# A change to a kernel

A Trainium2 kernel in Tile. Each change is traced through the code before it is run; then its result is given, and at the end why.

## The inputs

From the reference program:

~~~python
D_MODEL = 2048
BATCH = 1
SEQ = 256
DEPTH = 1
DEC_BATCH = 8
DEC_SEQ = 8
PAST_LEN = 2048
PAGE_SIZE = 128
D_A = D_MODEL
D_B = D_MODEL
CONV_A_WIDTH = 3
CONV_B_WIDTH = 31
D_FF = ((8 * D_MODEL // 3 + 255) // 256) * 256
RMS_EPS = 1e-6
LN_EPS = 1e-5
IN_SPLITS = [D_A, 2 * D_A, 3 * D_A, 3 * D_A + D_B, 3 * D_A + 2 * D_B, 3 * D_A + 2 * D_B + D_MODEL]
N_IN = 3 * D_A + 2 * D_B + 2 * D_MODEL
kernel_name = "hybrid_shortconv_conformerconv_decode_step"
_drawn_inputs = setup_inputs
def setup_inputs(seed: int = 0) -> dict:
    key = jax.random.key(seed)
    ks = jax.random.split(key, 20)
    f32 = jnp.float32
    nrm = lambda k, shape, scale: jax.random.normal(k, shape, f32) * scale
    return {
        "x_prompt": nrm(ks[0], (BATCH, SEQ, D_MODEL), 1.0),
        "x_sample": nrm(ks[1], (DEC_BATCH, DEC_SEQ, D_MODEL), 1.0),
        "state_conv_a": nrm(ks[2], (DEPTH, DEC_BATCH, CONV_A_WIDTH - 1, D_A), 0.5),
        "state_conv_b": nrm(ks[3], (DEPTH, DEC_BATCH, CONV_B_WIDTH - 1, D_B), 0.5),
        "norm_mix_g": 1.0 + nrm(ks[4], (DEPTH, D_MODEL), 0.02),
        "w_in": nrm(ks[5], (DEPTH, D_MODEL, N_IN), D_MODEL ** -0.5),
        "conv_a_w": nrm(ks[6], (DEPTH, CONV_A_WIDTH, D_A), CONV_A_WIDTH ** -0.5),
        "w_out_a": nrm(ks[7], (DEPTH, D_A, D_MODEL), D_A ** -0.5),
        "conv_b_w": nrm(ks[8], (DEPTH, CONV_B_WIDTH, D_B), CONV_B_WIDTH ** -0.5),
        "conv_b_bias": nrm(ks[9], (DEPTH, D_B), 0.02),
        "ln_b_g": 1.0 + nrm(ks[10], (DEPTH, D_B), 0.02),
        "ln_b_b": nrm(ks[11], (DEPTH, D_B), 0.02),
        "w_out_b": nrm(ks[12], (DEPTH, D_B, D_MODEL), D_B ** -0.5),
        "w_o": nrm(ks[13], (DEPTH, D_MODEL, D_MODEL), D_MODEL ** -0.5),
        "norm_ffn_g": 1.0 + nrm(ks[14], (DEPTH, D_MODEL), 0.02),
        "w_gate": nrm(ks[15], (DEPTH, D_MODEL, D_FF), D_MODEL ** -0.5),
        "w_up": nrm(ks[16], (DEPTH, D_MODEL, D_FF), D_MODEL ** -0.5),
        "w_down": nrm(ks[17], (DEPTH, D_FF, D_MODEL), D_FF ** -0.5),
        "final_norm_g": 1.0 + nrm(ks[18], (D_MODEL,), 0.02),
    }
def setup_inputs(seed=0):
    import zlib
    import numpy as np
    out = dict(_drawn_inputs(seed))
    spreads = {}
    factors = {'conv_b_bias': 4.284,
     'ln_b_g': 7.909,
     'ln_b_b': 8.0,
     'norm_ffn_g': 4.273,
     'final_norm_g': 2.845}
    for name, (base, spread) in spreads.items():
        noise = np.random.default_rng([zlib.crc32(name.encode()), seed]).standard_normal(out[name].shape)
        drawn = base * np.exp(spread * noise) if base else spread * noise
        out[name] = __import__('jax').numpy.asarray(drawn.astype(out[name].dtype))
    for name, factor in factors.items():
        out[name] = (out[name] * factor).astype(out[name].dtype)
    return out
~~~

## The kernel

This version passes the check below.

~~~python
from contextlib import ExitStack
import concourse.bass as bass
import concourse.tile as tile
from concourse import mybir
from concourse.masks import make_identity
from concourse._compat import with_exitstack
F32 = mybir.dt.float32
F32R = mybir.dt.float32r
I32 = mybir.dt.int32
AF = mybir.ActivationFunctionType
ALU = mybir.AluOpType
PSUM = bass.MemoryType.PSUM
P = 128
D = 2048
NC = D // P
T = 320
TP = 256
SB, SS = 8, 8
TS = SB * SS
WA, WB = 3, 31
DFF = 5632
NF = DFF // P
RMS_EPS = 1e-6
LN_EPS = 1e-5
KP = 4
NB = 256
RAW_BUFS = 5
SPL_BUFS = 3
SLOTS = 100
DMA_AHEAD = 4
SPL_AHEAD = 2
@with_exitstack
def trunk_kernel(ctx: ExitStack, tc: tile.TileContext, a):
    nc = tc.nc
    ve, ac, te = nc.vector, nc.scalar, nc.tensor
    const = ctx.enter_context(tc.tile_pool(name="const", bufs=1))
    io = ctx.enter_context(tc.tile_pool(name="io", bufs=1))
    wp = ctx.enter_context(tc.tile_pool(name="wp", bufs=SPL_BUFS))
    cp = ctx.enter_context(tc.tile_pool(name="cp", bufs=SLOTS))
    sm = ctx.enter_context(tc.tile_pool(name="sm", bufs=1))
    ps_acc = ctx.enter_context(tc.tile_pool(name="ps_acc", bufs=6, space=PSUM))
    ps_t = ctx.enter_context(tc.tile_pool(name="ps_t", bufs=2, space=PSUM))
    uid = [0]
    def nm(s):
        uid[0] += 1
        return f"{s}_{uid[0]}"
    def slot(s, dt=F32, shape=(P, T)):
        return cp.tile(list(shape), dt, tag="c", name=nm(s))
    def rows3(s):
        pair = io.tile([P, 2, D], F32, tag="pair", name=nm(s))
        one = io.tile([P, D], F32, tag="one", name=nm(s))
        return pair, [pair[:, 0, :], pair[:, 1, :], one]
    def pst(s, shape=(P, 512)):
        return ps_t.tile(list(shape), F32, tag="t", name=nm(s))
    xs_v = a["x_sample"].rearrange("b t d -> (b t) d")
    blk = [(0, P), (P, P), (2 * P, TS)]
    HD = D // 2
    xpair, xt = rows3("xt")
    xpv = a["x_prompt"][0].rearrange("(i p) d -> p i d", p=P)
    def load_x(c0, c1, queues):
        hs = slice(c0 * P, c1 * P)
        queues[0].dma_start(out=xpair[:, :, hs], in_=xpv[:, :, hs])
        queues[1].dma_start(out=xt[2][:TS, hs], in_=xs_v[:, hs])
    sp, aq = nc.sync, nc.scalar
    nc.gpsimd.memset(xt[2][TS:P, :], 0.0)
    load_x(0, 2, (sp, aq))
    grow = const.tile([NC, P], F32, name="grow")
    aq.dma_start(out=grow, in_=a["norm_mix_g"].rearrange("o (c p) -> (o c) p", p=P))
    idle = slot("idle", F32R)
    ve.memset(idle.bitcast(F32), 0.0)
    o = pst("spin")
    for _ in range(10):
        first = te.matmul(o[:, :T], idle[:, 0:P], idle, start=True, stop=True, skip_group_check=True).ins
    ident = const.tile([P, P], F32, name="ident")
    make_identity(nc, ident)
    ones = const.tile([P, P], F32, name="ones")
    nc.gpsimd.memset(ones, 1.0)
    warm = const.tile([P, 1], F32, name="warm")
    ac.activation(out=warm, in_=ones[:, 0:1], func=AF.Sigmoid)
    gmix = const.tile([P, NC], F32, name="gmix")
    with tc.issue_after(first):
        pp = pst("pp")
        te.transpose(out=pp[:, 0:NC], in_=grow, identity=ident[:NC, :NC])
    gm = ve.tensor_copy(out=gmix, in_=pp[:, 0:NC]).ins
    prow = const.tile([P, 5, P], F32, name="prow")
    prm = const.tile([P, 5 * P], F32, name="prm")
    def load_params():
        with tc.issue_after(last_load[0].ins):
            fetch_params()
    def fetch_params():
        r0 = 16
        for n, rows in (("norm_ffn_g", 16), ("conv_b_bias", 16), ("ln_b_g", 16), ("ln_b_b", 16)):
            nc.sync.dma_start(out=prow[r0 : r0 + rows, 0, :], in_=a[n].rearrange("o (c p) -> (o c) p", p=P))
            r0 += rows
        nc.sync.dma_start(out=prow[0:16, 0, :], in_=a["final_norm_g"].rearrange("(c p) -> c p", p=P))
        nc.sync.dma_start(out=prow[80:128, 0, :], in_=a["conv_a_w"].rearrange("o j (c p) -> (o j c) p", p=P))
        cbv = a["conv_b_w"].rearrange("o j (c p) -> (o j c) p", p=P)
        nc.sync.dma_start(out=prow[:, 1:4, :], in_=cbv[0:384].rearrange("(t q) p -> q t p", q=P))
        nc.sync.dma_start(out=prow[0:112, 4, :], in_=cbv[384:496])
    def turn_params():
        pp = pst("pp")
        for t in range(4):
            te.transpose(out=pp[:, t * P : (t + 1) * P], in_=prow[:, t, :], identity=ident)
        ve.tensor_copy(out=prm[:, 0:512], in_=pp)
        pp = pst("pp")
        te.transpose(out=pp[:, 0:112], in_=prow[0:112, 4, :], identity=ident[:112, :112])
        ve.tensor_copy(out=prm[:, 512:624], in_=pp[:, 0:112])
    def col(i):
        return prm[:, i : i + 1]
    g_mix = lambda c: gmix[:, c : c + 1]
    g_fin = lambda c: col(c)
    g_ffn = lambda c: col(16 + c)
    b_cb = lambda c: col(32 + c)
    g_ln = lambda c: col(48 + c)
    b_ln = lambda c: col(64 + c)
    w_ca = lambda j, c: col(80 + j * 16 + c)
    w_cb = lambda j, c: col(128 + j * 16 + c)
    pieces = []
    units = []
    def unit(w, n0, k0, nk, acts, post, nj=2):
        u = {"post": post, "acts": acts, "nk": nk, "nj": nj, "pieces": []}
        for k in range(0, nk, KP):
            q = {"w": w, "n0": n0, "k0": k0 + k, "ka": k, "n": min(KP, nk - k), "nb": nj * P}
            u["pieces"].append(len(pieces))
            pieces.append(q)
        units.append(u)
    def group(specs):
        us = []
        for w, n0, acts, post in specs:
            us.append({"post": post, "acts": acts, "nk": NC, "nj": 2, "pieces": []})
            units.append(us[-1])
        for k in range(0, NC, KP):
            for u, (w, n0, _, _) in zip(us, specs):
                u["pieces"].append(len(pieces))
                pieces.append({"w": w, "n0": n0, "k0": k, "ka": k, "n": KP, "nb": NB})
        return us
    nload = [0]
    after_load = {}
    last_load = [None]
    nsplit = [0]
    def load_to(i):
        while nload[0] <= min(i, len(pieces) - 1):
            q = pieces[nload[0]]
            n, nb = q["n"], q["nb"]
            r = wp.tile([P, KP, NB], F32, tag="raw", bufs=RAW_BUFS, name=nm("raw"))
            step = 2 if nload[0] == 0 else n
            for k in range(0, n, step):
                r0 = (q["k0"] + k) * P
                last_load[0] = nc.sync.dma_start(
                    out=r[:, k : k + step, :nb],
                    in_=q["w"][r0 : r0 + step * P, q["n0"] : q["n0"] + nb].rearrange("(k p) n -> p k n", p=P),
                )
                if (nload[0], k) in after_load:
                    after_load[nload[0], k]()
            q["raw"] = r
            nload[0] += 1
    def split_to(i):
        while nsplit[0] <= min(i, len(pieces) - 1):
            q = pieces[nsplit[0]]
            load_to(nsplit[0])
            n, nb = q["n"], q["nb"]
            h = wp.tile([P, KP, NB], F32R, tag="whi", name=nm("whi"))
            l = wp.tile([P, KP, NB], F32R, tag="wlo", name=nm("wlo"))
            q["hi"], q["lo"] = h, l
            if nsplit[0]:
                split(q, 0, n)
            nsplit[0] += 1
    def split(q, k0, k1):
        ks, nb = slice(k0, k1), q["nb"]
        ac.copy(out=q["hi"][:, ks, :nb], in_=q["raw"][:, ks, :nb])
        ve.tensor_tensor(
            out=q["lo"][:, ks, :nb], in0=q["raw"][:, ks, :nb], in1=q["hi"][:, ks, :nb].bitcast(F32), op=ALU.subtract
        )
    late = []
    def flush_late():
        for f in late:
            f()
        late.clear()
    bg = []
    credit = [0.0]
    def pump(us):
        credit[0] = min(credit[0], 0.0) + us
        while bg and credit[0] > 0:
            c, f = bg.pop(0)
            f()
            credit[0] -= c
    def drain():
        pump(1e9)
        credit[0] = 0.0
    def begin(u):
        acc = [ps_acc.tile([P, 512], F32, tag="acc", name=nm("acc")) for _ in range(u["nj"])]
        hi, lo = u["acts"]()
        nk = u["nk"]
        def prod(q, k, j):
            kk = q["ka"] + k
            wh = q["hi"][:, k, j * P : (j + 1) * P]
            wl = q["lo"][:, k, j * P : (j + 1) * P]
            o = acc[j][:, :T]
            te.matmul(o, wh, hi[kk], start=(kk == 0), stop=False)
            te.matmul(o, wh, lo[kk], start=False, stop=False)
            return te.matmul(o, wl, hi[kk], start=False, stop=(kk == nk - 1)).ins
        return acc, prod
    last_mm = [first]
    def run_group(us, at):
        on = [begin(u) for u in us]
        for r in range(NC // KP):
            for m, u in enumerate(us):
                pi = u["pieces"][r]
                load_to(pi + DMA_AHEAD)
                acc, prod = on[m]
                for k in range(KP):
                    at(r, m, k)
                    if k == (2 if pi == 0 else 0):
                        with tc.issue_after(x_last["ac"]), tc.issue_after(x_last["ve"]):
                            split_to(pi + 1)
                    with tc.issue_after(last_mm[0]):
                        for j in range(2):
                            last = prod(pieces[pi], k, j)
                    last_mm[0] = last
                if r == NC // KP - 1:
                    u["post"](acc)
    def run(u, budget, pre=None, ahead=SPL_AHEAD):
        acc, prod = begin(u)
        for n, pi in enumerate(u["pieces"]):
            load_to(pi + DMA_AHEAD)
            if pre:
                pre(n)
            split_to(pi + ahead)
            q = pieces[pi]
            for k in range(q["n"]):
                for j in range(u["nj"]):
                    prod(q, k, j)
            if n == 0:
                flush_late()
            pump(budget)
        u["post"](acc)
    def hilo(val, s):
        h = slot(s + "h", F32R)
        l = slot(s + "l", F32R)
        ac.copy(out=h, in_=val)
        ve.tensor_tensor(out=l, in0=val, in1=h.bitcast(F32), op=ALU.subtract)
        return h, l
    def rsqrt(v, y, t, shape):
        s = tuple(slice(0, x) for x in shape)
        vv, yy, tt = v[s], y[s], t[s]
        ve.tensor_scalar(out=tt.bitcast(I32), in0=vv.bitcast(I32), scalar1=1, scalar2=None, op0=ALU.logical_shift_right)
        ve.tensor_scalar(
            out=yy.bitcast(I32), in0=tt.bitcast(I32), scalar1=-1.0, scalar2=float(0x5F3759DF), op0=ALU.mult, op1=ALU.add
        )
        for _ in range(3):
            ve.tensor_tensor(out=tt, in0=yy, in1=vv, op=ALU.mult)
            ve.scalar_tensor_tensor(out=tt, in0=tt, scalar=-0.5, in1=yy, op0=ALU.mult, op1=ALU.mult)
            ve.scalar_tensor_tensor(out=yy, in0=tt, scalar=1.5, in1=yy, op0=ALU.add, op1=ALU.mult)
    def csum(dst, src, c):
        if c == 0:
            ve.tensor_copy(out=dst, in_=src)
        else:
            ve.tensor_tensor(out=dst, in0=dst, in1=src, op=ALU.add)
    xs = tc.dram_tile([NC, P, T], F32, name="x_scratch")
    ss = sm.tile([P, 3], F32, name="ss")
    sq4 = sm.tile([P, 3, 4], F32, name="sq4")
    rst = sm.tile([P, 3], F32, name="rst")
    rtmp = sm.tile([P, 3], F32, name="rtmp")
    rb = sm.tile([P, T], F32, name="rb")
    xc = [None] * NC
    x_last = {}
    r_hi, r_lo = [None] * NC, [None] * NC
    h_hi, h_lo = [None] * NC, [None] * NC
    def x_chunk(c):
        px = pst("px")
        with tc.issue_after(last_mm[0]):
            for i, (t0, _) in enumerate(blk):
                last_mm[0] = te.transpose(
                    out=px[:, t0 : t0 + P], in_=xt[i][:, c * P : (c + 1) * P], identity=ident
                ).ins
        r_hi[c] = slot("rh", F32R)
        r_lo[c] = slot("rl", F32R)
        x_last["ac"] = ac.activation(out=r_hi[c], in_=px[:, :T], func=AF.Copy, scale=g_mix(c)).ins
        x_last["ve"] = ve.scalar_tensor_tensor(
            out=r_lo[c], in0=px[:, :T], scalar=g_mix(c), in1=r_hi[c].bitcast(F32), op0=ALU.mult, op1=ALU.subtract
        ).ins
        xc[c] = slot("xc")
        if c % 2:
            ve.tensor_copy(out=xc[c], in_=px[:, :T])
        else:
            ac.copy(out=xc[c], in_=px[:, :T])
    def x_squares(q):
        with tc.issue_after(x_last["ve"]), tc.issue_after(x_last["ac"]):
            for i in range(3):
                v = xt[i][:, q * 4 * P : (q + 1) * 4 * P]
                if i == 1:
                    ve.scalar_tensor_tensor(
                        out=v, in0=v, scalar=1.0, in1=v, op0=ALU.mult, op1=ALU.mult, accum_out=sq4[:, i, q : q + 1]
                    )
                else:
                    ac.activation(out=v, in_=v, func=AF.Square, accum_out=sq4[:, i, q : q + 1])
    def x_factor():
        ve.tensor_reduce(out=ss, in_=sq4, axis=mybir.AxisListType.X, op=ALU.add)
        ve.tensor_scalar(out=ss, in0=ss, scalar1=1.0 / D, scalar2=RMS_EPS, op0=ALU.mult, op1=ALU.add)
        rsqrt(ss, rst, rtmp, (P, 3))
        rps = pst("rps")
        for i, (t0, n) in enumerate(blk):
            dg = slot("dg", shape=(P, P))
            ve.tensor_scalar(out=dg[:n, :n], in0=ident[:n, :n], scalar1=rst[:n, i : i + 1], scalar2=None, op0=ALU.mult)
            te.matmul(rps[:, t0 : t0 + n], ones[:n, :], dg[:n, :n], start=(i == 0), stop=(i == 2), skip_group_check=True)
        ve.tensor_copy(out=rb, in_=rps[:, :T])
    def x_norm(c):
        with tc.issue_after(last_load[0].ins):
            nc.sync.dma_start(out=xs[c], in_=xc[c])
        hr = slot("hr")
        ve.scalar_tensor_tensor(out=hr, in0=xc[c], scalar=g_mix(c), in1=rb, op0=ALU.mult, op1=ALU.mult)
        h_hi[c], h_lo[c] = hilo(hr, "h")
    acts_r = lambda: (r_hi, r_lo)
    acts_h = lambda: (h_hi, h_lo)
    lnacc = sm.tile([P, T], F32, name="lnacc")
    mid = []
    def load_states(b):
        if not mid:
            mid.extend((io.tile([P, 2, D], F32, tag="pair", name=nm("win")), io.tile([P, D], F32, tag="one", name=nm("stb"))))
        sbv = a["state_conv_b"].rearrange("o b j d -> (o b j) d").rearrange("(i r) d -> r i d", i=2)
        with tc.issue_after(last_load[0].ins):
            nc.sync.dma_start(out=stb(b)[:120], in_=sbv[:, :, b * NB : (b + 1) * NB])
    def stb(b):
        return mid[1].rearrange("p (g i n) -> p g i n", g=4, i=2)[:, b % 4]
    def states_through():
        with tc.issue_after(last_load[0].ins):
            nc.sync.dma_start(out=a["new_b_s"][0, :, 0 : WB - 1 - SS, :], in_=a["state_conv_b"][0, :, SS : WB - 1, :])
    w_in = a["w_in"][0]
    O_B, O_C, O_V, O_GA, O_GB, O_SA, O_SB = (i * D for i in range(7))
    cb = [None] * NC
    sg = {}
    ex = [None] * NC
    def conv_b_tasks(c, up, st):
        tasks = []
        win = []
        def first():
            w = mid[0][:, c % 2, : (T // SS) * 40].rearrange("p (g k) -> p g k", k=40)
            win.append(w)
            nc.gpsimd.memset(w[:, 0:4, 0:32], 0.0)
            ub = up.rearrange("p (g t) -> p g t", t=SS)
            for i in range(5):
                g0 = 4 - i
                g1 = T // SS if i == 4 else TP // SS
                ac.copy(out=w[:, g0:g1, 8 * i : 8 * i + 8], in_=ub[:, 0 : g1 - g0, :])
            ac.copy(out=w[:, TP // SS :, 2:32], in_=st)
            cb[c] = slot("cb")
            ac.activation(out=cb[c], in_=up, func=AF.Identity, scale=w_cb(WB - 1, c), bias=b_cb(c))
        def tap(j):
            o = cb[c].rearrange("p (g t) -> p g t", t=SS)
            ve.scalar_tensor_tensor(out=o, in0=win[0][:, :, j + 2 : j + 10], scalar=w_cb(j, c), in1=o, op0=ALU.mult, op1=ALU.add)
        tasks.append((0.1, first))
        for j in range(WB - 2, -1, -1):
            tasks.append((0.42, lambda j=j: tap(j)))
        tasks.append((0.4, lambda: csum(lnacc, cb[c], c)))
        return tasks
    def post_gb(b, raw):
        def f(acc):
            if 1 < b < NC // 2 - 2:
                load_states(b + 2)
            if b == 4:
                load_state_a()
            for j in range(2):
                s = slot("sg")
                if raw:
                    ve.tensor_tensor(out=s, in0=acc[j][:, :T], in1=rb, op=ALU.mult)
                    ac.activation(out=s, in_=s, func=AF.Sigmoid)
                else:
                    ac.activation(out=s, in_=acc[j][:, :T], func=AF.Sigmoid)
                sg[2 * b + j] = s
        return f
    def turn_state_b(c):
        pt = pst("sT")
        for i in range(2):
            te.transpose(
                out=pt[:, i * 120 : (i + 1) * 120], in_=stb(c // 2)[:120, i, (c % 2) * P : (c % 2 + 1) * P], identity=ident[:120, :120]
            )
        ex[c] = slot("ext", shape=(P, SB, WB - 1))
        ac.copy(out=ex[c], in_=pt[:, 0:240].rearrange("p (b j) -> p b j", b=SB))
    def post_ga(b, raw):
        def f(acc):
            if b == 0:
                turn_params()
            uo = slot("uo", shape=(WB - 1 + TS, NB))
            for j in range(2):
                c = 2 * b + j
                turn_state_b(c)
                up = slot("up")
                ve.tensor_tensor(out=up, in0=acc[j][:, :T], in1=sg.pop(c), op=ALU.mult)
                if raw:
                    ve.tensor_tensor(out=up, in0=up, in1=rb, op=ALU.mult)
                pt = pst("uT")
                te.transpose(out=pt[: WB - 1 + TS, 0:P], in_=up[:, TP - (WB - 1) : T], identity=ident)
                ac.copy(out=uo[:, j * P : (j + 1) * P], in_=pt[: WB - 1 + TS, 0:P])
                bg.extend(conv_b_tasks(c, up, ex[c]))
            cs = slice(b * NB, (b + 1) * NB)
            nc.sync.dma_start(out=a["new_b_p"][0, 0, :, cs], in_=uo[: WB - 1])
            nc.sync.dma_start(out=a["new_b_s"][0, :, WB - 1 - SS : WB - 1, cs], in_=uo[WB - 1 :])
        return f
    csb = {}
    cva = {}
    sta = {}
    sar = []
    cvg = [None]
    a_hi, a_lo = [None] * NC, [None] * NC
    SR = SB * (WA - 1)
    VG = 7
    def load_state_a():
        for h in range(2):
            rows = slot("sar", shape=(P, P))
            for c in range(NC // 2):
                nc.sync.dma_start(
                    out=rows[c * SR : (c + 1) * SR, :],
                    in_=a["state_conv_a"].rearrange("o b j d -> (o b j) d")[:, (h * NC // 2 + c) * P : (h * NC // 2 + c + 1) * P],
                )
            sar.append(rows)
    def turn_state_a():
        t = slot("sta", shape=(P, NC * SR))
        pt = pst("aT")
        for h in range(2):
            te.transpose(out=pt[:, h * P : (h + 1) * P], in_=sar[h], identity=ident)
        ac.copy(out=t, in_=pt[:, 0 : NC * SR])
        sta[0] = t
    def rows_a(c0, n):
        w = 2 * (SB + 1)
        pt = pst("vT")
        te.transpose(out=pt[: w * n, 0:P], in_=cvg[0], identity=ident)
        vo = slot("vo", shape=(w * VG, P))
        ac.copy(out=vo[: w * n, :], in_=pt[: w * n, 0:P])
        cs = slice(c0 * P, (c0 + n) * P)
        nc.sync.dma_start(out=a["new_a_p"][0, 0, :, cs].rearrange("j (c p) -> j c p", p=P), in_=vo[: 2 * n])
        nc.sync.dma_start(
            out=a["new_a_s"][0, :, :, cs].rearrange("b j (c p) -> (b j) c p", p=P), in_=vo[2 * n : w * n]
        )
    def post_c(b):
        def f(acc):
            if b == 0:
                turn_state_a()
            for j in range(2):
                s = slot("cs")
                ac.copy(out=s, in_=acc[j][:, :T])
                csb[2 * b + j] = s
        return f
    def post_v(b):
        def f(acc):
            for j in range(2):
                c = 2 * b + j
                cvp = slot("cvp")
                cve = slot("cve", shape=(P, SB, WA - 1 + SS))
                ac.copy(out=cve[:, :, 0 : WA - 1], in_=sta[0][:, c * SR : (c + 1) * SR].rearrange("p (b j) -> p b j", b=SB))
                ve.tensor_tensor(out=cvp, in0=acc[j][:, :T], in1=csb.pop(c), op=ALU.mult)
                ac.copy(out=cve[:, :, WA - 1 :], in_=cvp[:, TP:T].rearrange("p (b t) -> p b t", b=SB))
                g, cg = c - c % VG, c % VG
                ng = min(VG, NC - g)
                if cg == 0:
                    cvg[0] = slot("cvl", shape=(P, 2 * (SB + 1) * ng))
                ac.copy(
                    out=cvg[0].rearrange("p (i t c) -> p i t c", t=2, c=ng)[:, :, :, cg],
                    in_=cvp[:, TP - SS : T].rearrange("p (i t) -> p i t", t=SS)[:, :, SS - 2 :],
                )
                if cg == ng - 1:
                    rows_a(g, ng)
                o = slot("ca")
                os_ = o[:, TP:T].rearrange("p (b t) -> p b t", b=SB)
                ac.activation(out=o, in_=cvp, func=AF.Copy, scale=w_ca(2, c))
                for t in (1, 0):
                    s_ = WA - 1 - t
                    oo = o[:, s_:TP]
                    ve.scalar_tensor_tensor(out=oo, in0=cvp[:, 0 : TP - s_], scalar=w_ca(t, c), in1=oo, op0=ALU.mult, op1=ALU.add)
                    ve.scalar_tensor_tensor(out=os_, in0=cve[:, :, t : t + SS], scalar=w_ca(t, c), in1=os_, op0=ALU.mult, op1=ALU.add)
                cva[c] = o
        return f
    def post_b(b):
        def f(acc):
            for j in range(2):
                c = 2 * b + j
                v = slot("av")
                ve.tensor_tensor(out=v, in0=acc[j][:, :T], in1=cva.pop(c), op=ALU.mult)
                a_hi[c], a_lo[c] = hilo(v, "a")
        return f
    mu = rb
    lnv = sm.tile([P, T], F32, name="lnv")
    lnr = sm.tile([P, T], F32, name="lnr")
    lnt = sm.tile([P, T], F32, name="lnt")
    z_hi, z_lo = [None] * NC, [None] * NC
    def ln_tasks():
        tasks = []
        def mean():
            p = pst("mu")
            te.matmul(p[:, :T], ones, lnacc, start=True, stop=True)
            ve.tensor_scalar(out=mu, in0=p[:, :T], scalar1=1.0 / D, scalar2=None, op0=ALU.mult)
        tasks.append((0.5, mean))
        def center(c):
            ve.tensor_tensor(out=cb[c], in0=cb[c], in1=mu, op=ALU.subtract)
            q = slot("sq")
            ac.activation(out=q, in_=cb[c], func=AF.Square)
            csum(lnacc, q, c)
        for c in range(NC):
            tasks.append((0.8, lambda c=c: center(c)))
        def var():
            p = pst("var")
            te.matmul(p[:, :T], ones, lnacc, start=True, stop=True)
            ve.tensor_scalar(out=lnv, in0=p[:, :T], scalar1=1.0 / D, scalar2=LN_EPS, op0=ALU.mult, op1=ALU.add)
            rsqrt(lnv, lnr, lnt, (P, T))
        tasks.append((5.0, var))
        def norm(c):
            z = cb[c]
            ve.tensor_tensor(out=z, in0=z, in1=lnr, op=ALU.mult)
            s = slot("sz")
            ac.activation(out=s, in_=z, func=AF.Sigmoid, scale=g_ln(c), bias=b_ln(c))
            ve.tensor_scalar(out=z, in0=z, scalar1=g_ln(c), scalar2=b_ln(c), op0=ALU.mult, op1=ALU.add)
            ve.tensor_tensor(out=z, in0=z, in1=s, op=ALU.mult)
        for c in range(NC):
            tasks.append((1.1, lambda c=c: norm(c)))
        return tasks
    def zsplit(c):
        z_hi[c], z_lo[c] = hilo(cb[c], "z")
    gts = {}
    m_a = [None] * NC
    m_hi, m_lo = [None] * NC, [None] * NC
    def post_gate(b):
        def f(acc):
            for j in range(2):
                s = slot("gt")
                ac.activation(out=s, in_=acc[j][:, :T], func=AF.Sigmoid)
                gts[2 * b + j] = s
        return f
    def post_ya(b):
        def f(acc):
            for j in range(2):
                c = 2 * b + j
                m_a[c] = slot("ma")
                ve.tensor_tensor(out=m_a[c], in0=acc[j][:, :T], in1=gts.pop(c), op=ALU.mult)
        return f
    def post_yb(b):
        def f(acc):
            for j in range(2):
                c = 2 * b + j
                t = slot("mt")
                ve.tensor_tensor(out=t, in0=acc[j][:, :T], in1=gts.pop(c), op=ALU.mult)
                ve.tensor_tensor(out=t, in0=t, in1=m_a[c], op=ALU.add)
                m_hi[c], m_lo[c] = hilo(t, "m")
        return f
    x2 = [None] * NC
    g_hi, g_lo = [None] * NC, [None] * NC
    facc, rf = lnacc, lnr
    def post_o(b):
        def f(acc):
            for j in range(2):
                c = 2 * b + j
                xr = slot("xr")
                nc.sync.dma_start(out=xr, in_=xs[c])
                x2[c] = slot("x2")
                ve.tensor_tensor(out=x2[c], in0=acc[j][:, :T], in1=xr, op=ALU.add)
                h = slot("gh", F32R)
                l = slot("gl", F32R)
                ac.activation(out=h, in_=x2[c], func=AF.Copy, scale=g_ffn(c))
                ve.scalar_tensor_tensor(out=l, in0=x2[c], scalar=g_ffn(c), in1=h.bitcast(F32), op0=ALU.mult, op1=ALU.subtract)
                g_hi[c], g_lo[c] = h, l
                q = slot("sq")
                ac.activation(out=q, in_=x2[c], func=AF.Square)
                csum(facc, q, c)
        return f
    def ffn_stat():
        p = pst("fv")
        te.matmul(p[:, :T], ones, facc, start=True, stop=True)
        ve.tensor_scalar(out=lnv, in0=p[:, :T], scalar1=1.0 / D, scalar2=RMS_EPS, op0=ALU.mult, op1=ALU.add)
        rsqrt(lnv, rf, lnt, (P, T))
    f_hi, f_lo = [None] * NF, [None] * NF
    fp = {}
    def post_g(f0):
        def f(acc):
            for j in range(2):
                t = slot("ft")
                s = slot("fs")
                ve.tensor_tensor(out=t, in0=acc[j][:, :T], in1=rf, op=ALU.mult)
                ac.activation(out=s, in_=t, func=AF.Sigmoid)
                ve.tensor_tensor(out=t, in0=t, in1=s, op=ALU.mult)
                ve.tensor_tensor(out=t, in0=t, in1=rf, op=ALU.mult)
                fp[f0 + j] = t
        return f
    def post_u(f0):
        def f(acc):
            for j in range(2):
                t = fp.pop(f0 + j)
                ve.tensor_tensor(out=t, in0=acc[j][:, :T], in1=t, op=ALU.mult)
                f_hi[f0 + j], f_lo[f0 + j] = hilo(t, "f")
        return f
    def post_d1(b):
        def f(acc):
            for j in range(2):
                c = 2 * b + j
                ve.tensor_tensor(out=x2[c], in0=acc[j][:, :T], in1=x2[c], op=ALU.add)
        return f
    yt = []
    pv = []
    pv_last = [None]
    outs = [a["y_prompt"][0, 0:P], a["y_prompt"][0, P:TP], a["y_sample"].rearrange("b t d -> (b t) d")]
    def tok_sum(src, first, last):
        for i, (t0, n) in enumerate(blk):
            pv_last[0] = te.matmul(pv[0][:n, i : i + 1], src[:, t0 : t0 + n], ones[:, 0:1], start=(first and i == 0), stop=last, skip_group_check=True).ins
    def last_chunk(acc, c):
        x3 = x2[c]
        ve.tensor_tensor(out=x3, in0=acc[:, :T], in1=x3, op=ALU.add)
        xg = slot("xg")
        q = slot("sq")
        ac.activation(out=q, in_=x3, func=AF.Square)
        ve.tensor_scalar(out=xg, in0=x3, scalar1=g_fin(c), scalar2=None, op0=ALU.mult)
        return xg, q
    def post_d2(c0, n):
        def f(acc):
            if not yt:
                yt.extend(rows3("yt")[1])
            for j in range(n):
                c = c0 + j
                xg, q = last_chunk(acc[j], c)
                fin = c == NC - 1
                if fin:
                    pv.append(pst("pv"))
                    tok_sum(facc, True, False)
                    tok_sum(q, False, True)
                else:
                    csum(facc, q, c)
                if c == 0:
                    ac.activation(out=warm, in_=facc[:, 0:1], func=AF.Sqrt)
                if fin:
                    with tc.issue_after(pv_last[0]):
                        pa = to_rows(xg)
                    finish(pa)
                else:
                    late.append(lambda c=c, xg=xg: rows_out(c, xg))
        return f
    def to_rows(xg):
        pa = pst("ya")
        for i, (t0, n) in enumerate(blk):
            te.transpose(out=pa[:n, i * P : (i + 1) * P], in_=xg[:, t0 : t0 + n], identity=ident)
        return pa
    def rows_out(c, xg):
        pa = to_rows(xg)
        cs = slice(c * P, (c + 1) * P)
        ac.copy(out=yt[0][:, cs], in_=pa[:, 0:P])
        ac.copy(out=yt[1][:, cs], in_=pa[:, P : 2 * P])
        ac.copy(out=yt[2][:TS, cs], in_=pa[:TS, 2 * P : 3 * P])
    def finish(pa):
        p = pv[0]
        ve.tensor_scalar(out=ss[:, 0:2], in0=p[:, 0:2], scalar1=1.0 / D, scalar2=RMS_EPS, op0=ALU.mult, op1=ALU.add)
        ve.tensor_scalar(out=ss[:TS, 2:3], in0=p[:TS, 2:3], scalar1=1.0 / D, scalar2=RMS_EPS, op0=ALU.mult, op1=ALU.add)
        ac.activation(out=rtmp, in_=ss, func=AF.Sqrt)
        ve.reciprocal(out=rst, in_=rtmp)
        ve.tensor_tensor(out=rtmp, in0=rst, in1=rst, op=ALU.mult)
        ve.tensor_tensor(out=rtmp, in0=rtmp, in1=ss, op=ALU.mult)
        ve.tensor_scalar(out=rtmp, in0=rtmp, scalar1=-0.5, scalar2=1.5, op0=ALU.mult, op1=ALU.add)
        ve.tensor_tensor(out=rst, in0=rst, in1=rtmp, op=ALU.mult)
        for i, (_, n) in enumerate(blk):
            r = rst[:n, i : i + 1]
            for h in range(2):
                lo_, hi_ = h * HD, h * HD + HD - h * P
                md = lo_ + 640
                ve.tensor_scalar(out=yt[i][:n, lo_:md], in0=yt[i][:n, lo_:md], scalar1=r, scalar2=None, op0=ALU.mult)
                ac.activation(out=yt[i][:n, md:hi_], in_=yt[i][:n, md:hi_], func=AF.Copy, scale=r)
                if h:
                    ve.tensor_scalar(out=yt[i][:n, hi_:D], in0=pa[:n, i * P : (i + 1) * P], scalar1=r, scalar2=None, op0=ALU.mult)
                nc.sync.dma_start(out=outs[i][:, h * HD : (h + 1) * HD], in_=yt[i][:n, h * HD : (h + 1) * HD])
    wg, wu, wd = a["w_gate"][0], a["w_up"][0], a["w_down"][0]
    seq = []
    def add(w, n0, k0, nk, acts, post, budget, nj=2, **kw):
        unit(w, n0, k0, nk, acts, post, nj)
        seq.append((len(units) - 1, budget, kw))
    def mark(f):
        seq.append((f, 0, None))
    def at_start(r, m, k):
        if r == 0 and m == 0:
            if k == 0:
                x_chunk(0)
                split_to(0)
                x_chunk(1)
                with tc.issue_after(gm):
                    split(pieces[0], 0, 2)
            elif k == 1:
                x_chunk(2)
                split(pieces[0], 2, 4)
            elif k == 2:
                x_chunk(3)
        elif m and r < 3 and k % 2:
            x_chunk(4 * r + 2 * m + 2 + k // 2)
        elif m == 0 and k == 1:
            x_squares(r - 1)
        elif r == 3 and m == 0 and k == 2:
            x_squares(3)
            x_factor()
        elif r == 3 and m == 1 and k == 0:
            load_params()
            for b in range(4):
                load_states(b)
    def pre_h(base, of):
        def f(n):
            for c in range((base + n) * NC // of, (base + n + 1) * NC // of):
                x_norm(c)
        return f
    BG1, BG2, BG3 = 1.3, 1.3, 1.1
    first_units = group([
        (w_in, O_GB, acts_r, post_gb(0, True)),
        (w_in, O_GA, acts_r, post_ga(0, True)),
        (w_in, O_GB + NB, acts_r, post_gb(1, True)),
    ])
    add(w_in, O_GA + NB, 0, NC, acts_r, post_ga(1, True), 0.9, pre=pre_h(0, 12))
    add(w_in, O_GB + 2 * NB, 0, NC, acts_r, post_gb(2, True), 0.9, pre=pre_h(4, 12))
    add(w_in, O_GA + 2 * NB, 0, NC, acts_r, post_ga(2, True), 0.9, pre=pre_h(8, 12))
    for b in range(3, NC // 2):
        add(w_in, O_GB + b * NB, 0, NC, acts_h, post_gb(b, False), BG1)
        add(w_in, O_GA + b * NB, 0, NC, acts_h, post_ga(b, False), BG1)
    mark(states_through)
    for b in range(NC // 2):
        add(w_in, O_C + b * NB, 0, NC, acts_h, post_c(b), BG2)
        add(w_in, O_V + b * NB, 0, NC, acts_h, post_v(b), BG2)
        add(w_in, O_B + b * NB, 0, NC, acts_h, post_b(b), BG2)
    mark(lambda: bg.extend(ln_tasks()))
    for b in range(NC // 2):
        add(w_in, O_SA + b * NB, 0, NC, acts_h, post_gate(b), BG3)
        add(a["w_out_a"][0], b * NB, 0, NC, lambda: (a_hi, a_lo), post_ya(b), BG3)
    mark(lambda: bg.extend((0.8, lambda c=c: zsplit(c)) for c in range(NC)))
    for b in range(NC // 2):
        add(w_in, O_SB + b * NB, 0, NC, acts_h, post_gate(b), BG3)
    mark(drain)
    for b in range(NC // 2):
        add(a["w_out_b"][0], b * NB, 0, NC, lambda: (z_hi, z_lo), post_yb(b), 0)
    for b in range(NC // 2):
        add(a["w_o"][0], b * NB, 0, NC, lambda: (m_hi, m_lo), post_o(b), 0)
    mark(ffn_stat)
    HF = NF // 2
    for half in range(2):
        for b in range(HF // 2):
            f0 = half * HF + 2 * b
            add(wg, f0 * P, 0, NC, lambda: (g_hi, g_lo), post_g(f0), 0)
            add(wu, f0 * P, 0, NC, lambda: (g_hi, g_lo), post_u(f0), 0)
        acts = lambda half=half: (f_hi[half * HF : (half + 1) * HF], f_lo[half * HF : (half + 1) * HF])
        if half == 0:
            for b in range(NC // 2):
                add(wd, b * NB, 0, HF, acts, post_d1(b), 0)
        else:
            for b in range(NC // 2 - 1):
                add(wd, b * NB, HF, HF, acts, post_d2(2 * b, 2), 0)
            for c in (NC - 2, NC - 1):
                add(wd, c * P, HF, HF, acts, post_d2(c, 1), 0, nj=1)
    sps = (sp, sp)
    after_load[0, 0] = lambda: load_x(2, 4, sps)
    after_load[2, 0] = lambda: load_x(4, 8, sps)
    after_load[5, 0] = lambda: load_x(8, 12, sps)
    after_load[8, 0] = lambda: load_x(12, 16, sps)
    run_group(first_units, at_start)
    for what, budget, kw in seq:
        if callable(what):
            what()
        else:
            run(units[what], budget, **kw)
_INS = [
    "x_prompt", "x_sample", "state_conv_a", "state_conv_b", "norm_mix_g", "w_in", "conv_a_w", "w_out_a",
    "conv_b_w", "conv_b_bias", "ln_b_g", "ln_b_b", "w_out_b", "w_o", "norm_ffn_g", "w_gate", "w_up", "w_down",
    "final_norm_g",
]
_OUTS = [
    ("y_prompt", (1, TP, D)),
    ("y_sample", (SB, SS, D)),
    ("new_a_p", (1, 1, WA - 1, D)),
    ("new_b_p", (1, 1, WB - 1, D)),
    ("new_a_s", (1, SB, WA - 1, D)),
    ("new_b_s", (1, SB, WB - 1, D)),
]
def kernel(**inputs):
    import numpy as _np
    import concourse.bacc as _bacc
    import concourse.tile as _tile
    from concourse import mybir as _mybir
    from concourse.bass_utils import run_bass_kernel_spmd as _run
    nc = _bacc.Bacc("TRN2", target_bir_lowering=False, num_devices=1)
    arrays, args = {}, {}
    for name in _INS:
        x = _np.ascontiguousarray(inputs[name])
        arrays[f"in_{name}"] = x
        args[name] = nc.dram_tensor(f"in_{name}", x.shape, _mybir.dt.from_np(x.dtype), kind="ExternalInput").ap()
    for name, shape in _OUTS:
        args[name] = nc.dram_tensor(f"out_{name}", shape, F32, kind="ExternalOutput").ap()
    with _tile.TileContext(nc, schedule_with_timeline_sim=True) as tc:
        trunk_kernel(tc, args)
    r = _run(nc, [arrays], core_ids=[0])
    return tuple(r.results[0][f"out_{name}"] for name, _ in _OUTS)
~~~

## The check

Each version is built for the chip and then run in the instruction-level simulator with its race detector on. The run must end, and the outputs must be finite and agree with the reference within bounds. A version can fail by a data race, a semaphore race, a deadlock, NaN or inf, wrong values, a read of memory that it has not written, or a refusal by the build. The simulator fills memory that was never written with NaN and refuses most reads of bytes that still belong to an earlier tile. Tile gives a tile its slot at its first write; tiles of one tag take their slots in the order in which the code first writes them, while other ready work may be reordered; a deadlock over slots is found when the kernel is built.

## Change 1, to the kernel above

~~~diff
--- before.py
+++ after.py
@@ -98,13 +98,14 @@
         nc.sync.dma_start(out=prow[:, 1:4, :], in_=cbv[0:384].rearrange("(t q) p -> q t p", q=P))
         nc.sync.dma_start(out=prow[0:112, 4, :], in_=cbv[384:496])
     def turn_params():
-        pp = pst("pp")
-        for t in range(4):
-            te.transpose(out=pp[:, t * P : (t + 1) * P], in_=prow[:, t, :], identity=ident)
-        ve.tensor_copy(out=prm[:, 0:512], in_=pp)
-        pp = pst("pp")
-        te.transpose(out=pp[:, 0:112], in_=prow[0:112, 4, :], identity=ident[:112, :112])
-        ve.tensor_copy(out=prm[:, 512:624], in_=pp[:, 0:112])
+        with tc.issue_after(last_mm[0]):
+            pp = pst("pp")
+            for t in range(4):
+                te.transpose(out=pp[:, t * P : (t + 1) * P], in_=prow[:, t, :], identity=ident)
+            ve.tensor_copy(out=prm[:, 0:512], in_=pp)
+            pp = pst("pp")
+            last_mm[0] = te.transpose(out=pp[:, 0:112], in_=prow[0:112, 4, :], identity=ident[:112, :112]).ins
+            ve.tensor_copy(out=prm[:, 512:624], in_=pp[:, 0:112])
     def col(i):
         return prm[:, i : i + 1]
     g_mix = lambda c: gmix[:, c : c + 1]
@@ -229,7 +230,7 @@
             q = pieces[pi]
             for k in range(q["n"]):
                 for j in range(u["nj"]):
-                    prod(q, k, j)
+                    last_mm[0] = prod(q, k, j)
             if n == 0:
                 flush_late()
             pump(budget)
@@ -298,11 +299,17 @@
         ve.tensor_reduce(out=ss, in_=sq4, axis=mybir.AxisListType.X, op=ALU.add)
         ve.tensor_scalar(out=ss, in0=ss, scalar1=1.0 / D, scalar2=RMS_EPS, op0=ALU.mult, op1=ALU.add)
         rsqrt(ss, rst, rtmp, (P, 3))
+    def x_spread():
         rps = pst("rps")
-        for i, (t0, n) in enumerate(blk):
-            dg = slot("dg", shape=(P, P))
-            ve.tensor_scalar(out=dg[:n, :n], in0=ident[:n, :n], scalar1=rst[:n, i : i + 1], scalar2=None, op0=ALU.mult)
-            te.matmul(rps[:, t0 : t0 + n], ones[:n, :], dg[:n, :n], start=(i == 0), stop=(i == 2), skip_group_check=True)
+        dg = []
+        for i in range(3):
+            dg.append(slot("dg", shape=(P, P)))
+            ve.tensor_scalar(out=dg[i], in0=ident, scalar1=rst[:, i : i + 1], scalar2=None, op0=ALU.mult)
+        with tc.issue_after(last_mm[0]):
+            for i, (t0, n) in enumerate(blk):
+                last_mm[0] = te.matmul(
+                    rps[:, t0 : t0 + n], ones, dg[i][:, :n], start=(i == 0), stop=(i == 2), skip_group_check=True
+                ).ins
         ve.tensor_copy(out=rb, in_=rps[:, :T])
     def x_norm(c):
         with tc.issue_after(last_load[0].ins):
@@ -330,7 +337,7 @@
     cb = [None] * NC
     sg = {}
     ex = [None] * NC
-    def conv_b_tasks(c, up, st):
+    def conv_b_tasks(c, up):
         tasks = []
         win = []
         def first():
@@ -342,7 +349,7 @@
                 g0 = 4 - i
                 g1 = T // SS if i == 4 else TP // SS
                 ac.copy(out=w[:, g0:g1, 8 * i : 8 * i + 8], in_=ub[:, 0 : g1 - g0, :])
-            ac.copy(out=w[:, TP // SS :, 2:32], in_=st)
+            ac.copy(out=w[:, TP // SS :, 2:32], in_=ex[c])
             cb[c] = slot("cb")
             ac.activation(out=cb[c], in_=up, func=AF.Identity, scale=w_cb(WB - 1, c), bias=b_cb(c))
         def tap(j):
@@ -370,20 +377,18 @@
         return f
     def turn_state_b(c):
         pt = pst("sT")
-        for i in range(2):
-            te.transpose(
-                out=pt[:, i * 120 : (i + 1) * 120], in_=stb(c // 2)[:120, i, (c % 2) * P : (c % 2 + 1) * P], identity=ident[:120, :120]
-            )
+        with tc.issue_after(last_mm[0]):
+            for i in range(2):
+                last_mm[0] = te.transpose(
+                    out=pt[:, i * 120 : (i + 1) * 120], in_=stb(c // 2)[:120, i, (c % 2) * P : (c % 2 + 1) * P], identity=ident[:120, :120]
+                ).ins
         ex[c] = slot("ext", shape=(P, SB, WB - 1))
         ac.copy(out=ex[c], in_=pt[:, 0:240].rearrange("p (b j) -> p b j", b=SB))
     def post_ga(b, raw):
         def f(acc):
-            if b == 0:
-                turn_params()
             uo = slot("uo", shape=(WB - 1 + TS, NB))
             for j in range(2):
                 c = 2 * b + j
-                turn_state_b(c)
                 up = slot("up")
                 ve.tensor_tensor(out=up, in0=acc[j][:, :T], in1=sg.pop(c), op=ALU.mult)
                 if raw:
@@ -391,7 +396,7 @@
                 pt = pst("uT")
                 te.transpose(out=pt[: WB - 1 + TS, 0:P], in_=up[:, TP - (WB - 1) : T], identity=ident)
                 ac.copy(out=uo[:, j * P : (j + 1) * P], in_=pt[: WB - 1 + TS, 0:P])
-                bg.extend(conv_b_tasks(c, up, ex[c]))
+                bg.extend(conv_b_tasks(c, up))
             cs = slice(b * NB, (b + 1) * NB)
             nc.sync.dma_start(out=a["new_b_p"][0, 0, :, cs], in_=uo[: WB - 1])
             nc.sync.dma_start(out=a["new_b_s"][0, :, WB - 1 - SS : WB - 1, cs], in_=uo[WB - 1 :])
@@ -687,14 +692,29 @@
         elif r == 3 and m == 0 and k == 2:
             x_squares(3)
             x_factor()
-        elif r == 3 and m == 1 and k == 0:
+        elif (r, m, k) == (2, 2, 0):
             load_params()
-            for b in range(4):
-                load_states(b)
+            load_states(0)
+        elif (r, m, k) == (3, 1, 1):
+            x_spread()
+            load_states(1)
+        elif (r, m, k) == (3, 2, 0):
+            turn_params()
+            load_states(2)
+            load_states(3)
+        elif r == 3 and m == 2 and k > 1:
+            turn_state_b(k - 2)
     def pre_h(base, of):
         def f(n):
             for c in range((base + n) * NC // of, (base + n + 1) * NC // of):
                 x_norm(c)
+        return f
+    def pre_s(b, more=None):
+        def f(n):
+            if more:
+                more(n)
+            if n % 2:
+                turn_state_b(2 * b + n // 2)
         return f
     BG1, BG2, BG3 = 1.3, 1.3, 1.1
     first_units = group([
@@ -702,12 +722,12 @@
         (w_in, O_GA, acts_r, post_ga(0, True)),
         (w_in, O_GB + NB, acts_r, post_gb(1, True)),
     ])
-    add(w_in, O_GA + NB, 0, NC, acts_r, post_ga(1, True), 0.9, pre=pre_h(0, 12))
+    add(w_in, O_GA + NB, 0, NC, acts_r, post_ga(1, True), 0.9, pre=pre_s(1, pre_h(0, 12)))
     add(w_in, O_GB + 2 * NB, 0, NC, acts_r, post_gb(2, True), 0.9, pre=pre_h(4, 12))
-    add(w_in, O_GA + 2 * NB, 0, NC, acts_r, post_ga(2, True), 0.9, pre=pre_h(8, 12))
+    add(w_in, O_GA + 2 * NB, 0, NC, acts_r, post_ga(2, True), 0.9, pre=pre_s(2, pre_h(8, 12)))
     for b in range(3, NC // 2):
         add(w_in, O_GB + b * NB, 0, NC, acts_h, post_gb(b, False), BG1)
-        add(w_in, O_GA + b * NB, 0, NC, acts_h, post_ga(b, False), BG1)
+        add(w_in, O_GA + b * NB, 0, NC, acts_h, post_ga(b, False), BG1, pre=pre_s(b))
     mark(states_through)
     for b in range(NC // 2):
         add(w_in, O_C + b * NB, 0, NC, acts_h, post_c(b), BG2)
~~~

### Trace

1. The hunks in diff order.
   - `turn_params`: same transposes and copies into `prm` (PSUM tag "t"), now inside `issue_after(last_mm[0])`, with `last_mm` updated by the last one.
   - `run`: `last_mm[0]` now records every `prod`.
   - `x_factor` now ends after `rsqrt` into `rst`. A new `x_spread` builds three full `dg` tiles, makes three matmuls into `rps`, and copies to `rb`.
   - `conv_b_tasks`: loses `st`, reads `ex[c]` when the task runs.
   - `turn_state_b`: transposes ordered after `last_mm[0]`.
   - `post_ga`: no longer calls `turn_params` or `turn_state_b`.
   - `at_start`: `load_params` and `load_states(0)` at (2,2,0); `x_spread` and `load_states(1)` at (3,1,1); `turn_params` and two loads at (3,2,0); `turn_state_b(0)` and `(1)` at (3,2,2) and (3,2,3).
   - `pre_s`, and its use on the GA units from b=1 up.

2. `turn_params` at (3,2,0). Does any reader of `prm` come before it? `post_ga(0)` is called after (3,1,3), so earlier, but it only extends `bg` with closures. `w_cb` and `b_cb` are evaluated inside `first` and `tap`, and `run_group` never pumps `bg`. The first `pump` is in the first `run`, after (3,2,0). `g_mix` uses `gmix`, not `prm`. The `prow` DMAs are issued at (2,2,0), ahead of the transposes. This closes.

3. `run` recording `last_mm`. `prod` returns the instruction of its third matmul, so the value is of the same kind as in `run_group`. The uses are edges from earlier TensorE work to later TensorE work in code order, so by themselves they form no cycle.

4. `x_spread`, operands. `rst` is now read on all 128 partitions in column 2, where `xt[2]` holds 64 tokens. Are rows 64..127 written? `nc.gpsimd.memset(xt[2][TS:P, :], 0.0)` writes them, `x_squares` squares all 128 rows with `accum_out=sq4[:, i, q : q + 1]`, and `ss` there becomes RMS_EPS, giving a finite `rst`. `dg[2][:, :64]` has zeros in rows 64..127, because `ident` is diagonal, so the larger contraction adds zero. Columns 0..127, 128..255 and 256..319 of `rps` lie in one bank. `start=True` only on i=0 clears the bits of the bank; the Trainium skill's PSUM page says a matmul without that flag overwrites where the bit is clear, so the other two column ranges are right. The values are as before.

5. `x_spread`, time. Who reads `rb`, and does each reader follow the copy `ve.tensor_copy(out=rb, in_=rps[:, :T])`? The readers are `post_gb(b, True)`, `post_ga(b, True)` and `x_norm`. The loop in `run_group`, which the diff leaves alone, ends each m of the last round with `if r == NC // KP - 1: u["post"](acc)`. That line is inside `for m, u in enumerate(us)` and after the k loop.

   By hand for r=3 (NC // KP - 1 = 3):
   - m=0, k=0: no branch applies.
   - m=0, k=1: `x_squares(2)`.
   - m=0, k=2: `x_squares(3)` and `x_factor()`, which now stops at `rst`.
   - m=0, k=3: nothing. Then `post_gb(0, True)` is called.
   - m=1, k=0: nothing.
   - m=1, k=1: `x_spread()`, the first write of `rb`.
   - m=1, k=3 ends, then `post_ga(0, True)`.
   - m=2 ends, then `post_gb(1, True)`.

6. Does `post_gb(0, True)` truly read `rb` there and not later? Its body runs at once: with `raw` true it emits `ve.tensor_tensor(out=s, in0=acc[j][:, :T], in1=rb, op=ALU.mult)` for j=0 and 1, followed by a Sigmoid. No `late` or `bg` deferral is involved. `b` is 0, so neither load branch runs.

   Is there an earlier write of `rb` under that name or another? `rb = sm.tile([P, T], F32, name="rb")` is only the declaration. `mu = rb` is an alias written by `mean` in `ln_tasks`, queued much later. Before the change `x_factor` wrote `rb` at (3,0,2), ahead of that post; now the only write before LN is in `x_spread`.

   Could dependency tracking move the write in front? The read comes first in code order, so the later copy is a write-after-read against it, which keeps the copy after the read. Two [128, 320] fp32 reads therefore see memory that nobody has written, on every schedule. The simulator fills such memory with NaN, and `rb` does not even have its slot from a first write at that moment.

7. `load_states(0)` at (2,2,0): its first write takes the "one" slot of `xt[2]`, while `x_chunk(14)`, `x_chunk(15)` and `x_squares` still use `xt` afterwards. Can that block? The DMA waits for the release of the old tile, which depends on all its accessors; none of these waits on the new tile, and the other ready SP loads may go ahead. No cycle is shown by the printed lines.

8. `turn_state_b` against `stb`. For c=0,1 it runs at (3,2,2) and (3,2,3), after `load_states(0)`. For b=1, `pre_s` runs it at n=1 and n=3 with c=2 and 3, after `load_states(1)`. For b=7 the state is loaded at `post_gb(5)` into group 3, whose earlier content b=3 was turned in the GA unit of b=3. `ex[c]` is written before the tasks of `post_ga(b)` are queued for b≥1, and for b=0 before the first pump. This place is sound.

9. Weighing. The parameter move, the state transposes and the wider `dg` hold. The split of `x_factor` does not: the post of unit 0 falls between `x_factor` at (3,0,2) and `x_spread` at (3,1,1), so `rb` is read before its first write. This is certain and comes before any output value is compared. The forecast is a failure on a read of memory never written; NaN in the sigmoid chain would be the same fault seen later.

Verdict before the run: it reads memory that it has not written, or goes out of bounds (chance of passing: 3 in 100).

### Result

The version read memory that it had not written, or went out of bounds.

~~~text
RuntimeError: Attempt to read data for sbuf tensor rb_118 (id: 20) accessed memory that's uninitialized
~~~

## Trying a fix

Steps 5, 6 and 9 found it: rb_118 is the rb tile, read by post_gb(0, True) after (3,0,3), while x_spread first writes it at (3,1,1). A repair must put that write before the post; (3,0,3) is the last place, and keeps the split from x_factor.

~~~diff
--- before.py
+++ after.py
@@ -696,6 +696,7 @@
             load_params()
             load_states(0)
+        elif (r, m, k) == (3, 0, 3):
+            x_spread()
         elif (r, m, k) == (3, 1, 1):
-            x_spread()
             load_states(1)
         elif (r, m, k) == (3, 2, 0):
~~~

At (3,0,3) no earlier branch catches the call, so the copy into rb precedes both reads of post_gb(0, True) and every later reader. The three matmuls join the chain one unit earlier and wait only on squares and x_factor, already emitted; no cycle appears. The early load_states(0), which must wait for the release of xt[2], was built but perhaps never simulated, and is the main remaining risk. Chance of passing: 88 in 100.

The patched version passed the check.

The run confirms the order: `rb` is written before `post_gb(0, True)` reads it, and the early `load_states(0)` passed too; the patched version was not run on a chip. It cures the fault. It gives up having the unit 0 products of k=3 and the unit 1 products of k=0 ahead of the spread matmuls. Posting unit 0 after `x_spread` at (3,1,1) would also put the reads after the write. "wait only on squares and x_factor": they also wait on the `dg` scalings inside `x_spread`.

## Why change 1 failed

The deciding rule is how Tile orders accesses: the write that a reader needs must be traced before that reader. Tile takes a copy traced later as a write after that read, so no schedule can supply the value. In the original kernel `x_factor` made that write itself at (3,0,2), ahead of the first post of round 3, and this protected all readers.

A chip would meet the fault too: the code would multiply the gate inputs by whatever SBUF held, and the sigmoids feed `up` and the outputs (not run).

The trace in hindsight. Steps 5 and 6 decided it, and they hold: the post of unit 0 falls between (3,0,3) and the old place of `x_spread`, and `mu = rb` gives no earlier write. The failure was the one foreseen. Step 5's list of readers leaves out `center`, which reads `rb` as `mu` after `mean` has written it; that does not touch the verdict.

Recounted: `x_squares(2)` at (3,0,1) is right; `x_chunk(14)` and `x_chunk(15)` do follow (2,2,0); the state for b=7 does go to group 3 after b=3 was turned there.

The patched version keeps the `load_states(0)` at (2,2,0), the full `dg` tiles and the `turn_state_b` placement, so its pass bears out in the simulator what steps 4, 7 and 8 say of them. Step 7 rested on Tile letting other SP loads go ahead, which the check's text allows ("other ready work may be reordered") and the kernel's lines alone do not show.

To carry over. When a change moves a write of a tile to a later place, run the code by hand and list every read of that tile, callbacks and aliases included, that is traced between the old and the new place.
